# A change to a kernel

A Trainium2 kernel in raw Bass. Each change is traced through the code before it is run; then its result is given, and at the end why.

## The inputs

From the reference program:

~~~python
D_MODEL = 1024
BATCH = 1
SEQ = 1024
DEPTH = 1
HEAD_DIM = D_MODEL // 16
ATTN_HEADS = 8
ATTN_KV_HEADS = 2
ATTN_GROUP = ATTN_HEADS // ATTN_KV_HEADS
ATTN_WIDTH = ATTN_HEADS * HEAD_DIM
KV_WIDTH = ATTN_KV_HEADS * HEAD_DIM
WINDOW = 128
BLOCK = 128
ROPE_THETA = 10000.0
POOL_WINDOWS = (2, 4, 8, 16)
POOL_GROUPS = 4
POOL_WIDTH = D_MODEL - ATTN_WIDTH
POOL_CH = POOL_WIDTH // POOL_GROUPS
MIX_WIDTH = ATTN_WIDTH + POOL_WIDTH
IN_WIDTH = ATTN_WIDTH + 2 * KV_WIDTH + POOL_WIDTH
PEER_HEADS = 8
PEER_N_KEYS = 128
PEER_N_EXPERTS = PEER_N_KEYS * PEER_N_KEYS
PEER_TOPK = 16
PEER_QDIM = 256
PEER_HALF = PEER_QDIM // 2
PEER_CHUNK = 128
DEEPNORM_ALPHA = (2.0 * DEPTH) ** 0.25
DEEPNORM_BETA = (8.0 * DEPTH) ** -0.25
LN_EPS = 1e-5
kernel_name = "hybrid_swa_sink_pool_peer_deepnorm_adaln"
_drawn_inputs = setup_inputs
def setup_inputs(seed: int = 0) -> dict:
    key = jax.random.key(seed)
    ks = jax.random.split(key, 20)
    def nrm(k, shape, s):
        return jax.random.normal(k, shape, jnp.float32) * s
    col_scale = jnp.concatenate([
        jnp.ones((ATTN_WIDTH + KV_WIDTH,), jnp.float32),
        jnp.full((KV_WIDTH + POOL_WIDTH,), DEEPNORM_BETA, jnp.float32)])
    return {
        "x": nrm(ks[0], (BATCH, SEQ, D_MODEL), 1.0),
        "c": nrm(ks[1], (BATCH, D_MODEL), 1.0),
        "w_ada": nrm(ks[2], (DEPTH, D_MODEL, 6 * D_MODEL), 0.1 * D_MODEL ** -0.5),
        "b_ada": nrm(ks[3], (DEPTH, 6 * D_MODEL), 0.02),
        "w_in": nrm(ks[4], (DEPTH, D_MODEL, IN_WIDTH), D_MODEL ** -0.5) * col_scale,
        "attn_sinks": nrm(ks[5], (DEPTH, ATTN_HEADS), 1.0),
        "w_pool": nrm(ks[6], (DEPTH, POOL_GROUPS, POOL_CH, POOL_CH), POOL_CH ** -0.5),
        "pool_scale": 1.0 + nrm(ks[7], (DEPTH, POOL_WIDTH), 0.02),
        "w_out": nrm(ks[8], (DEPTH, MIX_WIDTH, D_MODEL), DEEPNORM_BETA * MIX_WIDTH ** -0.5),
        "ln1_g": 1.0 + nrm(ks[9], (DEPTH, D_MODEL), 0.02),
        "ln1_b": nrm(ks[10], (DEPTH, D_MODEL), 0.02),
        "w_pq": nrm(ks[11], (DEPTH, D_MODEL, PEER_HEADS * PEER_QDIM), D_MODEL ** -0.5),
        "peer_k1": nrm(ks[12], (DEPTH, PEER_N_KEYS, PEER_HALF), PEER_HALF ** -0.5),
        "peer_k2": nrm(ks[13], (DEPTH, PEER_N_KEYS, PEER_HALF), PEER_HALF ** -0.5),
        "peer_u": nrm(ks[14], (DEPTH, PEER_N_EXPERTS, D_MODEL), D_MODEL ** -0.5),
        "peer_v": nrm(ks[15], (DEPTH, PEER_N_EXPERTS, D_MODEL), DEEPNORM_BETA),
        "ln2_g": 1.0 + nrm(ks[16], (DEPTH, D_MODEL), 0.02),
        "ln2_b": nrm(ks[17], (DEPTH, D_MODEL), 0.02),
    }
def setup_inputs(seed=0):
    import zlib
    import numpy as np
    out = dict(_drawn_inputs(seed))
    spreads = {}
    factors = {'attn_sinks': 8.0, 'pool_scale': 3.447, 'ln2_g': 2.86, 'ln2_b': 2.874}
    for name, (base, spread) in spreads.items():
        noise = np.random.default_rng([zlib.crc32(name.encode()), seed]).standard_normal(out[name].shape)
        drawn = base * np.exp(spread * noise) if base else spread * noise
        out[name] = __import__('jax').numpy.asarray(drawn.astype(out[name].dtype))
    for name, factor in factors.items():
        out[name] = (out[name] * factor).astype(out[name].dtype)
    return out
~~~

## The kernel

This version passes the check below. Parts that the changes do not touch are left out, as marked.

~~~python
from contextlib import ExitStack
import concourse.bass as bass
from concourse import mybir
ALU = mybir.AluOpType
ACT = mybir.ActivationFunctionType
AX = mybir.AxisListType
F32 = mybir.dt.float32
F32R = mybir.dt.float32r
BF16 = mybir.dt.bfloat16
U32 = mybir.dt.uint32
P = 128
D = 1024
DC = D // P
SEQ = 1024
TILES = SEQ // P
HD = 64
HALF = HD // 2
HEADS, KV_HEADS = 8, 2
QW, KVW = HEADS * HD, KV_HEADS * HD
POOLS = (2, 4, 8, 16)
PG = len(POOLS)
PW = D - QW
PEER_HEADS, KEYS, TOPK = 8, 128, 16
NQ = 2 * PEER_HEADS
EXPERTS = KEYS * KEYS
ALPHA = 2.0 ** 0.25
EPS = 1e-5
NEG = -1e30
LOWEST = -3.0e38
NB = 512
RECTS = ((0, 2, 16), (2, 8, 5), (8, 16, 1))
CAND = sum((a1 - a0) * w for a0, a1, w in RECTS)
ROW_START = [sum((min(a, a1) - a0) * w for a0, a1, w in RECTS if a > a0) for a in range(TOPK)]
NTH = TOPK - 1
HALF_T = 64
PIECES = SEQ // HALF_T
C_IDENT = 0
C_IOTA = C_IDENT + P
C_START = C_IOTA + P
C_DSTART = C_START + NTH
C_WIDTH = C_DSTART + NTH
M_MASK = 0
M_BAND = M_MASK + 4 * P
M_COS = M_BAND + PG * 3 * P
M_SIN = M_COS + TILES * HALF
M_WIDTH = M_SIN + TILES * HALF
class Chain:
    def __init__(self, eng, sem):
        self.eng, self.sem, self.n = eng, sem, 0
    def step(self, ins):
        ins.then_inc(self.sem, 1)
        self.n += 1
    def wait(self):
        self.eng.wait_ge(self.sem, self.n)
    def link(self, ins):
        self.step(ins)
        self.wait()
    def clear(self):
        self.wait()
        self.eng.sem_clear(self.sem)
        self.n = 0
def modulation(nc, d, keep):
    CH = 6 * D // NB
    RING = 3
    with ExitStack() as ctx:
        sb = lambda n, s, t=F32: ctx.enter_context(nc.sbuf_tensor(n, s, t))
        sem = lambda n: ctx.enter_context(nc.semaphore(n))
        c_col = sb("c_col", [P, DC])
        c_act = sb("c_act", [P, DC])
        c_rep = sb("c_rep", [P, DC, P])
        ones = sb("ones", [1, P])
        bias = sb("bias", [1, RING, NB])
        wada = sb("wada", [P, RING, DC, NB])
        pool_row = sb("pool_row", [PG, P])
        ps = [ctx.enter_context(nc.psum_tensor(f"ps_mod{i}", [P, NB], F32)) for i in range(2)]
        ps_turn = ctx.enter_context(nc.psum_tensor("ps_turn", [P, PG], F32))
        c_in, const_in, silu_done = sem("c_in"), sem("const_in"), sem("silu_done")
        ones_set, rep_ready = sem("ones_set"), sem("rep_ready")
        w_in = [sem(f"wada_in{i}") for i in range(RING)]
        mod_sum, mod_out = sem("mod_sum"), sem("mod_out")
        gate2_out, turned = sem("gate2_out"), sem("pool_turned")
        pool_ready, rows_in = sem("pool_ready"), sem("ada_rows_in")
        block = ctx.enter_context(nc.Block())
        w_view = d["w_ada"].rearrange("a (p j) n -> (a p) j n", j=DC)
        @block.sync
        def _(sp):
            sp.dma_start(c_col[:, :], d["c"].rearrange("a (p j) -> (a p) j", j=DC)).then_inc(c_in, 16)
            for n in range(CH):
                if n >= RING:
                    sp.wait_ge(mod_sum, n - RING + 1)
# ... lines 91 to 97 stand in the diff
        @block.gpsimd
        def _(pool):
            nc.gpsimd.memset(ones[:, :], 1.0).then_inc(ones_set, 1)
        @block.scalar
        def _(act):
            act.dma_start(keep["const"][:, :], d["const"]).then_inc(const_in, 16)
            act.dma_start(keep["mix_const"][:, :], d["mix_const"]).then_inc(keep["mix_in"], 16)
            act.dma_start(pool_row[:, :], d["pool_scale"].rearrange("a (g p) -> (a g) p", p=P)).then_inc(rows_in, 16)
            act.wait_ge(c_in, 16)
            nc.scalar.activation(c_act[:, :], c_col[:, :], ACT.Silu).then_inc(silu_done, 1)
        @block.tensor
        def _(pe):
            pe.wait_ge(const_in, 16)
            pe.wait_ge(rows_in, 16)
            nc.tensor.transpose(ps_turn[:, 0:PG], pool_row[:, :], keep["const"][0:PG, 0:PG]).then_inc(turned, 1)
            pe.wait_ge(rep_ready, 1)
            pe.wait_ge(ones_set, 1)
            for n in range(CH):
                pe.wait_ge(w_in[n % RING], 32 * (n // RING + 1))
                if n >= 2:
                    pe.wait_ge(mod_out, n - 1)
                for j in range(DC):
                    nc.tensor.matmul(ps[n % 2][:, :], c_rep[:, j, :], wada[:, n % RING, j, :], start=(j == 0), stop=False)
                nc.tensor.matmul(ps[n % 2][:, :], ones[:, :], bias[:, n % RING, :],
                                 start=False, stop=True).then_inc(mod_sum, 1)
        @block.vector
        def _(dve):
            dve.wait_ge(silu_done, 1)
            for j in range(DC):
                last = nc.vector.tensor_copy(c_rep[:, j, :], c_act[:, j:j + 1].to_broadcast([P, P]))
            last.then_inc(rep_ready, 1)
            dve.wait_ge(turned, 1)
            nc.vector.tensor_copy(keep["pool_col"][:, :], ps_turn[:, :]).then_inc(pool_ready, 1)
            for n in range(CH):
                dve.wait_ge(mod_sum, n + 1)
                kind = n * NB // D
# ... lines 134 to 143 stand in the diff
        sem = lambda n: ctx.enter_context(nc.semaphore(n))
        ps = lambda n, w: ctx.enter_context(nc.psum_tensor(n, [P, w], F32))
        const, mix_const, mod, h2T = keep["const"], keep["mix_const"], keep["mod"], keep["h2T"]
        ident = const[:, C_IDENT:C_IDENT + P]
        w_in, w_out = keep["w_in"], keep["w_out"]
        w_pool = sb("w_pool", [P, PG, P])
        ln_g, ln_b = sb("ln1_gain", [P, D]), sb("ln1_bias", [P, D])
        sink = sb("sink", [P, HEADS])
        xt, xr = sb("x_tile", [P, D]), sb("x_residual", [P, D])
        h, hT = sb("h_tile", [P, D]), sb("hT", [P, DC, P])
        rot_a, rot_b = sb("rot_a", [P, 10 * HD]), sb("rot_b", [P, 10 * HD])
        qk = sb("qk", [P, 10 * HD])
        qT, kT = sb("qT", [P, 4, P]), sb("kT", [P, 2, P])
        v, pin = sb("v", [P, 2, KVW]), sb("pool_in", [P, 2, PW])
        s = sb("scores", [P, 2, 4, 2 * P])
        pT = sb("probsT", [P, 8, P])
        small = sb("small", [P, 5, HEADS])
        pooledT = rot_a[:, 0:PW]
        mixT = sb("mixT", [P, DC, P])
        y, h2 = sb("y", [P, D]), sb("h2", [P, D])
        stats, mv, rstd = sb("stats", [P, 2, 6]), sb("mean_var", [P, 2]), sb("rstd", [P, 2])
        power = sb("power", [P, 1])
        ps_t, ps_p, ps_s, ps_o = ps("ps_t", 2 * NB), ps("ps_p", 3 * NB), ps("ps_s", 2 * NB), ps("ps_o", NB)
        w_ready, x_in, xr_in, x1_out = sem("mix_rows_in"), sem("x_in"), sem("xr_in"), sem("x1_out")
        zeroed = sem("zeroed")
        h_ready, h_turned, hT_ready, proj_done = sem("h_ready"), sem("h_turned"), sem("hT_ready"), sem("proj_done")
        rope_done, qk_turned, qkT_ready, vp_ready = sem("rope_done"), sem("qk_turned"), sem("qkT_ready"), sem("vp_ready")
        scores_done, s_ready, negm_ready, exp_done = sem("scores_done"), sem("s_ready"), sem("negm_ready"), sem("exp_done")
        rden_ready, probs_ready, pT_done, pT_ready = sem("rden_ready"), sem("probs_ready"), sem("pT_done"), sem("pT_ready")
        pv_done, mixa_ready, pooled_done, pooledT_ready = sem("pv_done"), sem("mixa_ready"), sem("pooled_done"), sem("pooledT_ready")
        y_done, mixb_ready, out_done, out_taken, res_done = (
            sem("y_done"), sem("mixb_ready"), sem("out_done"), sem("out_taken"), sem("res_done"))
        var_ready, rstd_ready, x1_ready, h2_ready = sem("var_ready"), sem("rstd_ready"), sem("x1_ready"), sem("h2_ready")
        h2_turned, h2T_ready = sem("h2_turned"), sem("h2T_ready")
        dve_chain, pool_chain = sem("dve_chain1"), sem("pool_chain1")
        block = ctx.enter_context(nc.Block())
        x_view = d["x"].rearrange("a (t p) n -> (a t) p n", p=P)
        def over_tiles(eng, body):
            body(0)
            body(1)
            with eng.Fori(2, TILES - 1) as i:
                body(i)
            body(TILES - 1)
        first = lambda i: isinstance(i, int) and i == 0
        final_tile = lambda i: isinstance(i, int) and i == TILES - 1
        @block.sync
        def _(sp):
            sp.dma_start(xt[:, :], x_view[0]).then_inc(x_in, 16)
            def store_x1(i):
# ... lines 193 to 204 stand in the diff
            store_x1(TILES - 1)
            sp.wait_ge(x1_out, 16 * TILES)
        @block.gpsimd
        def _(pool):
            nc.gpsimd.memset(kT[:, 0, :], 0.0).then_inc(zeroed, 1)
            nc.gpsimd.memset(v[:, 0, :], 0.0).then_inc(zeroed, 1)
            nc.gpsimd.memset(pin[:, 0, :], 0.0).then_inc(zeroed, 1)
            nc.gpsimd.memset(power[:, :], -0.5).then_inc(zeroed, 1)
            chain = Chain(pool, pool_chain)
            def make_h(i):
                pool.wait_ge(x_in, 16 * i + 16)
                if at_least(i, 1):
                    pool.wait_ge(h_turned, i)
                chain.link(nc.gpsimd.tensor_tensor(h[:, :], xt[:, :], mod[:, 1, :], ALU.mult))
                nc.gpsimd.tensor_tensor(h[:, :], h[:, :], mod[:, 0, :], ALU.add).then_inc(h_ready, 1)
                chain.clear()
            def make_h2(i):
                pool.wait_ge(var_ready, i + 1)
                nc.gpsimd.tensor_tensor(rstd[:, 0:1], rstd[:, 1:2], power[:, :], ALU.pow).then_inc(rstd_ready, 1)
                if at_least(i, 1):
                    pool.wait_ge(h2_turned, i)
                pool.wait_ge(x1_ready, i + 1)
                chain.link(nc.gpsimd.tensor_tensor(h2[:, :], y[:, :], mod[:, 4, :], ALU.mult))
                nc.gpsimd.tensor_tensor(h2[:, :], h2[:, :], mod[:, 3, :], ALU.add).then_inc(h2_ready, 1)
                chain.clear()
            def body(i):
                if not final_tile(i):
                    make_h(i + 1)
                if not first(i):
                    make_h2(i - 1)
            make_h(0)
            over_tiles(pool, body)
            make_h2(TILES - 1)
        @block.scalar
        def _(act):
            for dst, name in ((ln_g, "ln1_g"), (ln_b, "ln1_b")):
                act.dma_start(dst[:, :], d[name].to_broadcast([P, D])).then_inc(w_ready, 16)
            act.dma_start(sink[:, :], d["attn_sinks"].to_broadcast([P, HEADS])).then_inc(w_ready, 16)
            act.dma_start(w_pool[:, :, :], d["w_pool"].rearrange("a g p n -> (a p) g n")).then_inc(w_ready, 16)
            def take_hT(i):
                act.wait_ge(h_turned, i + 1)
                nc.scalar.activation(hT[:, :, :], ps_t[:, :].rearrange("p (j t) -> p j t", t=P), ACT.Copy).then_inc(hT_ready, 1)
            def take_values(i):
                act.wait_ge(proj_done, i + 1)
                nc.scalar.activation(pin[:, 1, :], ps_p[:, 2 * NB:3 * NB], ACT.Copy)
                act.wait_ge(rope_done, i + 1)
                nc.scalar.activation(v[:, 1, :], ps_p[:, QW + KVW:QW + 2 * KVW], ACT.Copy).then_inc(vp_ready, 1)
            def take_h2T(i):
                act.wait_ge(h2_turned, i + 1)
                nc.scalar.activation(h2T[:, :, bass.ds(i * P, P)], ps_t[:, :].rearrange("p (j t) -> p j t", t=P), ACT.Copy).then_inc(h2T_ready, 1)
            def body(i):
# ... lines 256 to 261 stand in the diff
                    act.wait_ge(negm_ready, 2 * i + r + 1)
                    for n in range(4):
                        hd = 4 * r + n
                        nc.scalar.activation(s[:, r, n, :], s[:, r, n, :], ACT.Exp, bias=small[:, 1, hd:hd + 1],
                                             accum_out=small[:, 2, hd:hd + 1])
                    last = nc.scalar.activation(small[:, 3, 4 * r:4 * r + 4], small[:, 3, 4 * r:4 * r + 4], ACT.Exp)
                    last.then_inc(exp_done, 1)
                for r in range(2):
                    act.wait_ge(exp_done, 2 * i + r + 1)
                    act.wait_ge(rden_ready, 2 * i + r + 1)
                    for n in range(4):
                        hd = 4 * r + n
# ... lines 274 to 287 stand in the diff
                    nc.scalar.activation(pin[:, 0, :], pin[:, 1, :], ACT.Copy).then_inc(moved, 1)
                    act.wait_ge(moved, i + 1)
                    take_values(i + 1)
            moved = ctx.enter_context(nc.semaphore("block_moved"))
            take_hT(0)
            take_values(0)
            over_tiles(act, body)
            take_h2T(TILES - 1)
# ... lines 296 to 310 stand in the diff
                for at, src, width in ((0, 0, QW), (QW, QW, 2 * KVW), (2 * NB, QW + 2 * KVW, PW)):
                    for j in range(DC):
                        last = nc.tensor.matmul(ps_p[:, at:at + width], hT[:, j, :], w_in[:, j, src:src + width],
                                                start=(j == 0), stop=(j == DC - 1))
# ... lines 315 to 320 stand in the diff
            def body(i):
                pe.wait_ge(rope_done, i + 1)
# ... lines 323 to 329 stand in the diff
                pe.wait_ge(vp_ready, i + 1)
                for g in range(PG):
                    own = M_BAND + (3 * g + (0 if first(i) else 1)) * P
                    prev = M_BAND + (3 * g + 2) * P
                    out = ps_o[:, g * P:(g + 1) * P]
                    nc.tensor.matmul(out, pin[:, 1, g * P:(g + 1) * P], mix_const[:, own:own + P], start=True, stop=False)
# ... lines 336 to 341 stand in the diff
                    for n in range(4):
                        last = nc.tensor.matmul(ps_s[:, n * 2 * P:(n + 1) * 2 * P], qT[HD * r:HD * r + HD, n, :],
                                                kT[HD * r:HD * r + HD, :, :], start=True, stop=True)
                    last.then_inc(scores_done, 1)
                score_round(0)
                pe.wait_ge(pooledT_ready, i + 1)
                for g in range(PG):
                    last = nc.tensor.matmul(ps_o[:, g * P:(g + 1) * P], w_pool[:, g, :],
                                            pooledT[:, g * P:(g + 1) * P], start=True, stop=True)
                last.then_inc(y_done, 1)
                pe.wait_ge(s_ready, 2 * i + 1)
# ... lines 353 to 369 stand in the diff
                        for k in range(2):
# ... lines 371 to 376 stand in the diff
                for half in range(2):
                    for j in range(DC):
# ... lines 379 to 384 stand in the diff
        @block.vector
        def _(dve):
# ... lines 387 to 393 stand in the diff
                cos = mix_const[:, bass.ds(i * HALF + M_COS, HALF)]
                sin = mix_const[:, bass.ds(i * HALF + M_SIN, HALF)]
                ra = rot_a[:, :].rearrange("p (n a c) -> p n a c", a=2, c=HALF)
                rb = rot_b[:, :].rearrange("p (n a c) -> p n a c", a=2, c=HALF)
                qk4 = qk[:, :].rearrange("p (n a c) -> p n a c", a=2, c=HALF)
                for a in range(2):
                    V.tensor_tensor(ra[:, :, a, :], src[:, :, a, :], cos.unsqueeze(1).to_broadcast([P, 10, HALF]), ALU.mult)
                    last = V.tensor_tensor(rb[:, :, a, :], src[:, :, 1 - a, :], sin.unsqueeze(1).to_broadcast([P, 10, HALF]), ALU.mult)
                chain.link(last)
                for a, op in ((0, ALU.subtract), (1, ALU.add)):
                    by_pair = lambda t: t[:, 0:HEADS, a, :].rearrange("p (g j) c -> p g j c", g=2)
                    V.tensor_tensor(qk4[:, 0:HEADS, a, :].rearrange("p (j g) c -> p g j c", g=2), by_pair(ra), by_pair(rb), op)
                    last = V.tensor_tensor(qk4[:, HEADS:, a, :], ra[:, HEADS:, a, :], rb[:, HEADS:, a, :], op)
                last.then_inc(rope_done, 1)
            def scores_and_max(i, r):
                hs = slice(4 * r, 4 * r + 4)
                dve.wait_ge(scores_done, 2 * i + r + 1)
                mask = mix_const[:, M_MASK:M_MASK + 2 * P] if first(i) else mix_const[:, M_MASK + 2 * P:M_MASK + 4 * P]
                V.scalar_tensor_tensor(s[:, r, :, :], ps_s[:, :].rearrange("p (n k) -> p n k", n=4), HD ** -0.5,
                                       mask.unsqueeze(1).to_broadcast([P, 4, 2 * P]), ALU.mult, ALU.add).then_inc(s_ready, 1)
                dve.wait_ge(s_ready, 2 * i + r + 1)
                chain.link(V.tensor_reduce(small[:, 0, hs], s[:, r, :, :], AX.X, ALU.max))
                chain.link(V.tensor_tensor(small[:, 0, hs], small[:, 0, hs], sink[:, hs], ALU.max))
                V.tensor_tensor(small[:, 3, hs], sink[:, hs], small[:, 0, hs], ALU.subtract)
                V.tensor_scalar(small[:, 1, hs], small[:, 0, hs], -1.0, None, ALU.mult).then_inc(negm_ready, 1)
            def denominators(i, r):
                hs = slice(4 * r, 4 * r + 4)
                dve.wait_ge(exp_done, 2 * i + r + 1)
                chain.link(V.tensor_tensor(small[:, 0, hs], small[:, 2, hs], small[:, 3, hs], ALU.add))
                V.reciprocal(small[:, 4, hs], small[:, 0, hs]).then_inc(rden_ready, 1)
            def norm_stats(i):
                dve.wait_ge(res_done, i + 1)
                V.bn_stats(stats[:, 0, :], y[:, 0:NB])
                chain.link(V.bn_stats(stats[:, 1, :], y[:, NB:D]))
                chain.link(V.bn_aggr(mv[:, :], stats[:, :, :]))
                V.tensor_scalar_add(rstd[:, 1:2], mv[:, 1:2], EPS).then_inc(var_ready, 1)
                chain.step(V.scalar_tensor_tensor(y[:, :], y[:, :], mv[:, 0:1], ln_g[:, :], ALU.subtract, ALU.mult))
            def norm_apply(i):
                chain.wait()
                dve.wait_ge(rstd_ready, i + 1)
                V.scalar_tensor_tensor(y[:, :], y[:, :], rstd[:, 0:1], ln_b[:, :], ALU.mult, ALU.add).then_inc(x1_ready, 1)
            def residual(i):
                dve.wait_ge(out_done, i + 1)
                if at_least(i, 1):
                    dve.wait_ge(x1_out, 16 * i)
                V.tensor_tensor(y[:, :], ps_s[:, :], mod[:, 2, :], ALU.mult).then_inc(out_taken, 1)
                dve.wait_ge(out_taken, i + 1)
                dve.wait_ge(xr_in, 16 * i + 16)
# ... lines 442 to 449 stand in the diff
                                keep["pool_col"][:, :].unsqueeze(2).to_broadcast([P, PG, P]), ALU.mult).then_inc(mixb_ready, 1)
                if not first(i):
                    norm_stats(i - 1)
                denominators(i, 0)
                denominators(i, 1)
                if not first(i):
                    norm_apply(i - 1)
                if not final_tile(i):
                    rope(i + 1)
                residual(i)
                chain.clear()
            rope(0)
            over_tiles(dve, body)
            norm_stats(TILES - 1)
            norm_apply(TILES - 1)
def in_pairs(eng, count, body, straight=1):
    for n in range(2 * straight):
        body(n, n % 2)
    with eng.Fori(straight, count // 2 - 1) as m:
        body(2 * m, 0)
        body(2 * m + 1, 1)
    body(count - 2, 0)
    body(count - 1, 1)
def at_least(n, k):
    return not isinstance(n, int) or n >= k
def one(view, n):
    if isinstance(n, int):
        return view[:, n]
    return view[:, bass.ds(n, 1)].rearrange("p m j n -> p (m j) n")
def queries(nc, d, keep):
    with ExitStack() as ctx:
        sb = lambda n, s, t=F32: ctx.enter_context(nc.sbuf_tensor(n, s, t))
        sem = lambda n: ctx.enter_context(nc.semaphore(n))
        ps = lambda n, w: ctx.enter_context(nc.psum_tensor(n, [P, w], F32))
        const, h2T, h_part = keep["const"], keep["h2T"], (keep["h_hi"], keep["h_lo"])
        ident = const[:, C_IDENT:C_IDENT + P]
        k_rows, keysT = sb("key_rows", [P, 2, P]), sb("keysT", [P, 2, P])
        w_raw = sb("wq_raw", [P, 2, DC, P])
        w_part = (sb("wq_hi", [P, 2, DC, P], F32R), sb("wq_lo", [P, 2, DC, P], F32R))
        qT = sb("queriesT", [P, 2, SEQ])
        score = sb("score_rows", [P, 2, TILES, P])
        ps_q = [ps(f"ps_q{e}", 2 * NB) for e in range(2)]
        ps_s = [ps(f"ps_s{e}", 2 * NB) for e in range(2)]
        keys_in, keys_turned, keysT_ready = sem("keys_in"), sem("keys_turned"), sem("keysT_ready")
        hi_ready, lo_ready = sem("h2_hi_ready"), sem("h2_lo_ready")
        w_in = [sem(f"wq_in{e}") for e in range(2)]
        whi_ready, wlo_ready = sem("wq_hi_ready"), sem("wq_lo_ready")
        q_done, qT_ready, s_done, s_ready = sem("q_done"), sem("qT_ready"), sem("s_done"), sem("s_rows_ready")
        stored = [sem(f"scores_stored{e}") for e in range(2)]
        block = ctx.enter_context(nc.Block())
        w_view = d["w_pq"].rearrange("a (j p) (m n) -> (a p) m j n", p=P, n=P)
        s_view = d["scores_keep"].rearrange("t p (m k) -> p m t k", k=KEYS)
        @block.sync
        def _(sp):
            sp.dma_start(k_rows[:, 0, :], d["peer_k1"].rearrange("a k c -> (a k) c")).then_inc(keys_in, 16)
            sp.dma_start(k_rows[:, 1, :], d["peer_k2"].rearrange("a k c -> (a k) c")).then_inc(keys_in, 16)
            def body(n, e):
                if at_least(n, 2):
                    sp.wait_ge(wlo_ready, n - 1)
                sp.dma_start(w_raw[:, e, :, :], one(w_view, n)).then_inc(w_in[e], 16)
            in_pairs(sp, NQ, body)
        @block.gpsimd
        def _(pool):
            def body(n, e):
                pool.wait_ge(s_ready, n + 1)
                pool.wait_ge(keys_in, 32)
                pool.dma_start(one(s_view, n), score[:, e, :, :]).then_inc(stored[e], 16)
            in_pairs(pool, NQ, body)
            for e in range(2):
                pool.wait_ge(stored[e], 16 * PEER_HEADS)
        @block.scalar
        def _(act):
            def w_hi(n, e):
                act.wait_ge(w_in[e], 8 * (n - e) + 16)
                if at_least(n, 2):
                    act.wait_ge(q_done, n - 1)
                nc.scalar.activation(w_part[0][:, e, :, :], w_raw[:, e, :, :], ACT.Copy).then_inc(whi_ready, 1)
            def body(n, e):
                if not isinstance(n, int) or n < NQ - 1:
                    w_hi(n + 1, 1 - e)
                act.wait_ge(q_done, n + 1)
                if at_least(n, 2):
                    act.wait_ge(s_done, n - 1)
                nc.scalar.activation(qT[:, e, :], ps_q[e][:, :], ACT.Copy).then_inc(qT_ready, 1)
            act.wait_ge(keys_turned, 1)
            nc.scalar.activation(keysT[:, :, :], ps_s[0][:, 0:2 * P].rearrange("p (a k) -> p a k", a=2), ACT.Copy).then_inc(keysT_ready, 1)
            w_hi(0, 0)
            for j in range(DC):
                nc.scalar.activation(h_part[0][:, j, :], h2T[:, j, :], ACT.Copy).then_inc(hi_ready, 1)
            in_pairs(act, NQ, body)
        @block.tensor
        def _(pe):
# ... lines 542 to 546 left out
            def key_scores(n, e):
                pe.wait_ge(qT_ready, n + 1)
                if at_least(n, 2):
# ... lines 550 to 553 left out
            def body(n, e):
# ... lines 555 to 558 left out
                if at_least(n, 2):
                    pe.wait_ge(qT_ready, n - 1)
                for half in range(2):
                    k = 0
                    for a, b in ((0, 0), (1, 0), (0, 1)):
                        if fresh and half == 0 and a == 1:
                            pe.wait_ge(wlo_ready, 1)
                        for j in range(DC):
                            if fresh and half == 0 and (a, b) != (1, 0):
                                pe.wait_ge(hi_ready if b == 0 else lo_ready, j + 1)
                            last = nc.tensor.matmul(ps_q[e][:, half * NB:(half + 1) * NB], w_part[a][:, e, j, :],
                                                    h_part[b][:, j, half * NB:(half + 1) * NB], start=(k == 0), stop=(k == 3 * DC - 1))
# ... lines 571 to 577 left out
        def _(dve):
            V = nc.vector
            def w_lo(n, e):
                dve.wait_ge(whi_ready, n + 1)
                if at_least(n, 2):
                    dve.wait_ge(q_done, n - 1)
                V.tensor_tensor(w_part[1][:, e, :, :], w_raw[:, e, :, :], w_part[0][:, e, :, :].bitcast(F32), ALU.subtract).then_inc(wlo_ready, 1)
            def rows_out(n, e):
                dve.wait_ge(s_done, n + 1)
                if at_least(n, 2):
                    dve.wait_ge(stored[e], 8 * (n - e))
                V.tensor_copy(score[:, e, :, :], ps_s[e][:, :].rearrange("p (t k) -> p t k", k=P)).then_inc(s_ready, 1)
            def body(n, e):
                if not isinstance(n, int) or n < NQ - 1:
                    w_lo(n + 1, 1 - e)
                if at_least(n, 1):
                    rows_out(n - 1, 1 - e)
            w_lo(0, 0)
            for j in range(DC):
# ... lines 597 to 600 left out
def routing(nc, d, keep):
# ... lines 602 to 606 left out
    with ExitStack() as ctx:
        sb = lambda n, s, t=F32: ctx.enter_context(nc.sbuf_tensor(n, s, t))
        sem = lambda n: ctx.enter_context(nc.semaphore(n))
        ps = lambda n, w: ctx.enter_context(nc.psum_tensor(n, [P, w], F32))
        const, h_part = keep["const"], (keep["h_hi"], keep["h_lo"])
# ... lines 612 to 614 left out
        gates = [keep["h2T"][:, :, :].rearrange("p j n -> p (j n)").rearrange("p (k t) -> p k t", t=HALF_T),
# ... lines 616 to 643 left out
        uT = (sb("uT_hi", [P, 2, DC, P], F32R), sb("uT_lo", [P, 2, DC, P], F32R))
        hid = sb("hid", [P, 2, SEQ])
        ps_u, ps_g = ps("ps_u", 2 * NB), ps("ps_gate", 2 * NB)
        ps_h = [ps(f"ps_h{e}", 2 * NB) for e in range(2)]
# ... lines 648 to 703 left out
        def _(pool):
            def load_scores(i):
                pool.dma_start(sc[:, :, :].rearrange("p n k -> p (n k)"), d["scores_keep"][i]).then_inc(scores_in, 16)
            def gate_unit(tile, unit):
                slot = unit % 2
                n = tile * UNITS + unit
                if at_least(n, 2):
# ... lines 711 to 727 left out
        def _(act):
            def u_hi(e, step, fresh=False):
                act.wait_ge(u_turned, step + 1)
                nc.scalar.activation(uT[0][:, e, :, :], ps_u[:, :].rearrange("p (j k) -> p j k", k=P), ACT.Copy).then_inc(uhi_ready, 1)
            def lo_rows(tile, unit):
                slot = unit % 2
                act.wait_ge(same_ready, tile * UNITS + unit + 1)
                for t in range(UNIT):
                    tok = slice(unit * UNIT + t, unit * UNIT + t + 1)
                    last = nc.scalar.activation(hot2[:, slot, t, 1, :], same[:, slot, t, :], ACT.Copy, scale=gate_part[1][:, tok])
                last.then_inc(lo_hot_ready, 1)
            def pair(i, c, step0, tile, units, unit0):
# ... lines 740 to 742 left out
                for e in range(2):
# ... lines 744 to 752 left out
                    if at_least(step, 2):
# ... lines 754 to 767 left out
            def take_routes(i):
                act.wait_ge(route_turned, i + 1)
                nc.scalar.activation(routeT[:, :, :], ps_g[:, 0:3 * P].rearrange("p (n t) -> p n t", t=P), ACT.Copy).then_inc(routeT_ready, 1)
# ... lines 771 to 774 left out
        def _(pe):
            def turn(e, step):
                pe.wait_ge(u_in[e], 8 * (step - e) + 16)
                if at_least(step, 1):
                    pe.wait_ge(ulo_ready, step)
                for j in range(DC):
                    last = nc.tensor.transpose(ps_u[:, j * P:(j + 1) * P], u_raw[:, e, j * P:(j + 1) * P], ident)
                last.then_inc(u_turned, 1)
            def hidden(e, step, quarter):
                half = quarter // 2
                if quarter == 0:
                    pe.wait_ge(ulo_ready, step + 1)
                    if at_least(step, 2):
                        pe.wait_ge(gelu_done, step - 1)
                products = [(a, b, j) for a, b in ((0, 0), (0, 1), (1, 0)) for j in range(DC)]
                for n in range(quarter % 2 * len(products) // 2, (quarter % 2 + 1) * len(products) // 2):
                    a, b, j = products[n]
                    last = nc.tensor.matmul(ps_h[e][:, half * NB:(half + 1) * NB], uT[a][:, e, j, :],
                                            h_part[b][:, j, half * NB:(half + 1) * NB],
# ... lines 794 to 796 left out
            def gate_unit(tile, unit):
# ... lines 798 to 801 left out
                for t in range(UNIT):
                    if t % (UNIT // FILLS) == 0 and at_least(n, 1):
# ... lines 804 to 821 left out
            def turn_routes(i):
                pe.wait_ge(route_ready, i + 1)
                if at_least(i, 1):
# ... lines 825 to 832 left out
        def _(dve):
# ... lines 834 to 941 left out
            def hot_rows(tile, unit):
# ... lines 943 to 945 left out
                if at_least(n, 2):
# ... lines 947 to 954 left out
            def take_gates(tile, unit):
                half, n = unit // (UNITS // 2), tile * UNITS + unit
                if unit % (UNITS // 2) == 0 and at_least(tile, 1):
                    dve.wait_ge(stored[half], 16 * tile)
                for f in range(FILLS):
                    dve.wait_ge(gate_done, FILLS * n + f + 1)
                    at = (unit * UNIT + f * UNIT // FILLS) % HALF_T
                    sums = ps_g[:, f * NB:(f + 1) * NB].rearrange("p (t a k) -> p k t a", a=2, k=KEYS)
# ... lines 963 to 997 left out
def outputs(nc, d, keep):
    G4 = 4
    GROUPS = KEYS // G4
    with ExitStack() as ctx:
        sb = lambda n, s, t=F32: ctx.enter_context(nc.sbuf_tensor(n, s, t))
        sem = lambda n: ctx.enter_context(nc.semaphore(n))
        ps = lambda n, w: ctx.enter_context(nc.psum_tensor(n, [P, w], F32))
        acc = keep["acc"]
# ... lines 1006 to 1010 left out
        ps_a = [ps(f"ps_a{e}", 2 * NB) for e in range(2)]
        ps_y = [ps(f"ps_y{b}", NB) for b in range(4)]
# ... lines 1013 to 1036 left out
        def _(sp):
            def body(g, slot):
                for e in range(G4):
                    step, raw, pr = G4 * g + e, e % 2, e // 2
                    if at_least(step, 2):
                        sp.wait_ge(gated, step - 1)
                    sp.dma_start(hid[:, raw, :], one2(hid_view, step)).then_inc(h_in[raw], 16)
                    if e % 2 == 0:
                        if at_least(g, 1):
# ... lines 1046 to 1048 left out
                    if at_least(step, 2):
# ... lines 1050 to 1084 left out
        def _(act):
            def body(g, slot):
                for e in range(G4):
                    step, raw = G4 * g + e, e % 2
                    act.wait_ge(v_in[raw], 16 * (2 * g + e // 2) + 16)
                    if at_least(g, 2) and e == 0:
                        act.wait_ge(y_done, (g - 1) * YP)
                    nc.scalar.activation(v_part[0][:, slot, e, :], v_raw[:, raw, :], ACT.Copy).then_inc(vhi_ready, 1)
                    act.wait_ge(gated, step + 1)
                    nc.scalar.activation(a_part[0][:, slot, e, :], ps_a[raw][:, :], ACT.Copy).then_inc(ahi_ready, 1)
            in_pairs(act, GROUPS, body)
            act.wait_ge(alo_ready, KEYS)
            for n in range(TILES + 1):
                if n < TILES:
# ... lines 1099 to 1101 left out
                    nc.scalar.activation(ps_a[n % 2][:, :], x1_rows[n // 2][:, n % 2, :], ACT.Copy, scale=ALPHA).then_inc(x1_scaled, 1)
                if n:
# ... lines 1104 to 1106 left out
                    nc.scalar.activation(acc[:, t, :], acc[:, t, :], ACT.Copy, scale=rstd[:, t, 0:1]).then_inc(scaled, 1)
        @block.tensor
        def _(pe):
            def body(g, slot):
                pe.wait_ge(alo_ready, G4 * g + G4)
                pe.wait_ge(vlo_ready, G4 * g + G4)
                for t in range(TILES):
                    if t >= 2 or at_least(g, 1):
                        pe.wait_ge(y_added, g * YP + 2 * t - 2)
                    for half in range(2):
                        n = 0
                        for e in range(G4):
                            for a, b in ((0, 0), (0, 1), (1, 0)):
                                last = nc.tensor.matmul(ps_y[(2 * t + half) % 4][:, :], a_part[a][:, slot, e, t * P:(t + 1) * P],
                                                        v_part[b][:, slot, e, half * NB:(half + 1) * NB],
# ... lines 1122 to 1126 left out
        def _(dve):
            V = nc.vector
            def add_out(g, q):
                t, half = q // 2, q % 2
                dve.wait_ge(y_done, g * YP + q + 1)
                if q == 0 and at_least(g, 1):
                    dve.wait_ge(y_added, g * YP)
                dst = acc[:, t, half * NB:(half + 1) * NB]
                if at_least(g, 1):
# ... lines 1136 to 1138 left out
            def body(g, slot):
                for e in range(G4):
# ... lines 1141 to 1143 left out
                    if at_least(step, 2):
# ... lines 1145 to 1147 left out
                    for q in range(BESIDE[e], BESIDE[e + 1]):
                        if at_least(g, 1):
# ... lines 1150 to 1152 left out
                for q in range(BESIDE[G4], YP):
                    if at_least(g, 1):
                        add_out(g - 1, q)
            chain = Chain(dve, dve_chain)
            def norm(t):
# ... lines 1158 to 1161 left out
                V.bn_stats(stats[:, t, 0, :], z[:, 0:NB])
                chain.link(V.bn_stats(stats[:, t, 1, :], z[:, NB:D]))
# ... lines 1164 to 1179 left out
def build(nc, d):
# ... lines 1181 to 1185 left out
    keep = {}
    with ExitStack() as ctx:
        sb = lambda n, s, t=F32: ctx.enter_context(nc.sbuf_tensor(n, s, t))
        keep["h2T"] = keep["acc"] = sb("h2T_then_sums", [P, DC, SEQ])
        with nc.sbuf_tensor("const", [P, C_WIDTH], F32) as const:
            keep["const"] = const
            with ExitStack() as mix:
                msb = lambda n, s: mix.enter_context(nc.sbuf_tensor(n, s, F32))
                keep["mod"], keep["pool_col"] = msb("mod", [P, 6, D]), msb("pool_col", [P, PG])
                keep["w_in"], keep["w_out"] = msb("w_in", [P, DC, QW + 2 * KVW + PW]), msb("w_out", [P, DC, D])
                keep["mix_const"] = msb("mix_const", [P, M_WIDTH])
                keep["mix_in"] = mix.enter_context(nc.semaphore("mix_weights_in"))
                modulation(nc, d, keep)
                mixing(nc, d, keep)
            with nc.sbuf_tensor("h_hi", [P, DC, SEQ], F32R) as h_hi, nc.sbuf_tensor("h_lo", [P, DC, SEQ], F32R) as h_lo:
                keep["h_hi"], keep["h_lo"] = h_hi, h_lo
                queries(nc, d, keep)
                routing(nc, d, keep)
        outputs(nc, d, keep)
_INS = ['x', 'c', 'w_ada', 'b_ada', 'w_in', 'attn_sinks', 'w_pool', 'pool_scale', 'w_out', 'ln1_g', 'ln1_b',
        'w_pq', 'peer_k1', 'peer_k2', 'peer_u', 'peer_v', 'ln2_g', 'ln2_b']
def shape_constants():
# ... lines 1208 to 1216 left out
    for g, w in enumerate(POOLS):
        own = (s <= t) & (t - s < w)
        prev = t + P - s < w
        first = np.where(own, 1.0 / np.minimum(t + 1, w), 0.0) - (s == t)
        for n, band_of in enumerate((first, own / w - (s == t), prev / w)):
# ... lines 1222 to 1251 left out
~~~

## The check

Each version is built for the chip and then run in the instruction-level simulator with its race detector on. The run must end, and the outputs must be finite and agree with the reference within bounds. A version can fail by a data race, a semaphore race, a deadlock, NaN or inf, wrong values, a read of memory that it has not written, or a refusal by the build. The simulator fills memory that was never written with NaN and refuses most reads of bytes that still belong to an earlier tile. The race detector takes semaphore waits and drains, with what follows from them, as order. Queue order serves between TensorE's matmuls and transposes, except in the row-tile case below; on another engine it does not order a compute instruction's write after an earlier compute instruction's read, whatever the distance. It also counts as data races, when nothing orders them, two engines on one PSUM bank and 32-partition quadrant, reads included; two matmuls from different row tiles of one tiling mode into one bank and quadrant; and two Pool instructions in which different Q7 cores both read or both write the same 16 partitions, the cores being counted from each operand's start partition. A wait on an engine's compute instruction covers its earlier compute instructions. Most reads of SBUF or PSUM bytes last written under another tensor's name are refused, padding included.

## Change 1, to the kernel above

~~~diff
--- before.py
+++ after.py
@@ -91,7 +91,8 @@
                 sp.dma_start(wada[:, n % RING, :, :],
                              w_view[:, :, n * NB:(n + 1) * NB]).then_inc(w_in[n % RING], 16)
                 sp.dma_start(bias[:, n % RING, :], d["b_ada"][:, n * NB:(n + 1) * NB]).then_inc(w_in[n % RING], 16)
-            load_mix_weights(sp, d, keep)
+                if n >= RING and n - RING < DC:
+                    load_mix_weights(sp, d, keep, n - RING)
             sp.wait_ge(mod_out, CH)
             sp.dma_start(d["gate2_keep"], keep["mod"][:, 5, :]).then_inc(gate2_out, 16)
             sp.wait_ge(gate2_out, 16)
@@ -134,10 +135,9 @@
                 one = 0.0 if kind in (0, 3) else 1.0
                 at = (n * NB) % D
                 nc.vector.tensor_scalar_add(keep["mod"][:, kind, at:at + NB], ps[n % 2][:, :], one).then_inc(mod_out, 1)
-def load_mix_weights(sp, d, keep):
-    ready = keep["mix_in"]
-    sp.dma_start(keep["w_in"][:, :, :], d["w_in"].rearrange("a (j p) n -> (a p) j n", p=P)).then_inc(ready, 16)
-    sp.dma_start(keep["w_out"][:, :, :], d["w_out"].rearrange("a (j p) n -> (a p) j n", p=P)).then_inc(ready, 16)
+def load_mix_weights(sp, d, keep, j):
+    for name in ("w_in", "w_out"):
+        sp.dma_start(keep[name][:, j, :], d[name].rearrange("a (j p) n -> (a p) j n", p=P)[:, j, :]).then_inc(keep["mix_in"], 16)
 def mixing(nc, d, keep):
     with ExitStack() as ctx:
         sb = lambda n, s, t=F32: ctx.enter_context(nc.sbuf_tensor(n, s, t))
@@ -193,12 +193,12 @@
                 sp.wait_ge(x1_ready, i + 1)
                 sp.dma_start(d["x1_keep"][i], y[:, :]).then_inc(x1_out, 16)
             def body(i):
+                if not final_tile(i):
+                    sp.wait_ge(h_ready, i + 1)
+                    sp.dma_start(xt[:, :], x_view[i + 1]).then_inc(x_in, 16)
                 if not first(i):
                     sp.wait_ge(res_done, i)
                 sp.dma_start(xr[:, :], x_view[i]).then_inc(xr_in, 16)
-                if not final_tile(i):
-                    sp.wait_ge(h_ready, i + 1)
-                    sp.dma_start(xt[:, :], x_view[i + 1]).then_inc(x_in, 16)
                 if not first(i):
                     store_x1(i - 1)
             over_tiles(sp, body)
@@ -256,6 +256,8 @@
                 act.wait_ge(qk_turned, i + 1)
                 nc.scalar.activation(qT[:, :, :], ps_t[:, 0:4 * P].rearrange("p (j t) -> p j t", t=P), ACT.Copy)
                 nc.scalar.activation(kT[:, 1, :], ps_t[:, 4 * P:5 * P], ACT.Copy).then_inc(qkT_ready, 1)
+                act.wait_ge(pooled_done, i + 1)
+                nc.scalar.activation(pooledT[:, :], ps_o[:, :], ACT.Copy).then_inc(pooledT_ready, 1)
                 if not final_tile(i):
                     take_hT(i + 1)
                 for r in range(2):
@@ -274,14 +276,17 @@
                         last = nc.scalar.activation(s[:, r, n, :], s[:, r, n, :], ACT.Copy, scale=small[:, 4, hd:hd + 1])
                     last.then_inc(probs_ready, 1)
                 for r in range(2):
-                    act.wait_ge(pT_done, 2 * i + r + 1)
-                    if r or not first(i):
-                        act.wait_ge(pv_done, 2 * i + r)
-                    nc.scalar.activation(pT[:, :, :], ps_t[:, :].rearrange("p (j t) -> p j t", t=P), ACT.Copy).then_inc(pT_ready, 1)
+                    for f in range(2):
+                        n = 4 * i + 2 * r + f
+                        act.wait_ge(pT_done, n + 1)
+                        if r or not first(i):
+                            act.wait_ge(pv_done, n - 1)
+                        nc.scalar.activation(pT[:, 4 * f:4 * f + 4, :], ps_t[:, f * NB:(f + 1) * NB].rearrange("p (j t) -> p j t", t=P),
+                                             ACT.Copy).then_inc(pT_ready, 1)
+                act.wait_ge(pv_done, 4 * i + 4)
+                nc.scalar.activation(mixT[:, 0:4, :], ps_o[:, :].rearrange("p (j t) -> p j t", t=P), ACT.Copy).then_inc(mixa_ready, 1)
                 if not first(i):
                     take_h2T(i - 1)
-                act.wait_ge(pv_done, 2 * i + 2)
-                nc.scalar.activation(mixT[:, 0:4, :], ps_o[:, :].rearrange("p (j t) -> p j t", t=P), ACT.Copy).then_inc(mixa_ready, 1)
                 if not final_tile(i):
                     nc.scalar.activation(kT[:, 0, :], kT[:, 1, :], ACT.Copy)
                     nc.scalar.activation(v[:, 0, :], v[:, 1, :], ACT.Copy)
@@ -296,15 +301,16 @@
         @block.tensor
         def _(pe):
             pe.wait_ge(zeroed, 4)
-            pe.wait_ge(keep["mix_in"], 48)
+            pe.wait_ge(keep["mix_in"], 16 * (1 + 2 * DC))
             pe.wait_ge(w_ready, 64)
-            def project(i):
+            def turn_h(i):
                 pe.wait_ge(h_ready, i + 1)
                 if at_least(i, 1):
                     pe.wait_ge(qkT_ready, i)
                 for j in range(DC):
                     last = nc.tensor.transpose(ps_t[:, j * P:(j + 1) * P], h[:, j * P:(j + 1) * P], ident)
                 last.then_inc(h_turned, 1)
+            def project(i):
                 if at_least(i, 1):
                     pe.wait_ge(vp_ready, i)
                 pe.wait_ge(hT_ready, i + 1)
@@ -315,6 +321,8 @@
                 last.then_inc(proj_done, 1)
             def turn_h2(i):
                 pe.wait_ge(h2_ready, i + 1)
+                if at_least(i, 1):
+                    pe.wait_ge(h2T_ready, i)
                 for j in range(DC):
                     last = nc.tensor.transpose(ps_t[:, j * P:(j + 1) * P], h2[:, j * P:(j + 1) * P], ident)
                 last.then_inc(h2_turned, 1)
@@ -323,7 +331,7 @@
                 if at_least(i, 2):
                     pe.wait_ge(h2T_ready, i - 1)
                 elif i == 1:
-                    pe.wait_ge(pT_ready, 2)
+                    pe.wait_ge(pT_ready, 4)
                 for j in range(4):
                     nc.tensor.transpose(ps_t[:, j * P:(j + 1) * P], qk[:, j * P:(j + 1) * P], ident)
                 nc.tensor.transpose(ps_t[:, 4 * P:5 * P], qk[:, QW:QW + KVW], ident).then_inc(qk_turned, 1)
@@ -336,6 +344,8 @@
                     last = nc.tensor.matmul(out, pin[:, 0, g * P:(g + 1) * P], mix_const[:, prev:prev + P], start=False, stop=True)
                 last.then_inc(pooled_done, 1)
                 pe.wait_ge(qkT_ready, i + 1)
+                if not final_tile(i):
+                    turn_h(i + 1)
                 if not first(i):
                     pe.wait_ge(out_taken, i)
                 def score_round(r):
@@ -353,17 +363,15 @@
                 score_round(1)
                 if not final_tile(i):
                     project(i + 1)
-                for r in range(2):
-                    pe.wait_ge(probs_ready, 2 * i + r + 1)
-                    if r:
-                        pe.wait_ge(pT_ready, 2 * i + 1)
-                    for n in range(8):
+                def turn_probs(r, f):
+                    if f == 0:
+                        pe.wait_ge(probs_ready, 2 * i + r + 1)
+                    for n in range(4 * f, 4 * f + 4):
                         last = nc.tensor.transpose(ps_t[:, n * P:(n + 1) * P], s[:, r, n // 2, (n % 2) * P:(n % 2 + 1) * P], ident)
                     last.then_inc(pT_done, 1)
-                    if r == 0:
-                        pe.wait_ge(mixb_ready, i + 1)
-                    pe.wait_ge(pT_ready, 2 * i + r + 1)
-                    for n in range(4):
+                def mix_values(r, f):
+                    pe.wait_ge(pT_ready, 4 * i + 2 * r + f + 1)
+                    for n in range(2 * f, 2 * f + 2):
                         hd = 4 * r + n
                         at = HD * (hd % 2)
                         out = ps_o[at:at + HD, (hd // 2) * P:(hd // 2 + 1) * P]
@@ -371,6 +379,15 @@
                             last = nc.tensor.matmul(out, v[:, k, r * HD:(r + 1) * HD], pT[:, 2 * n + k, :],
                                                     start=(k == 0), stop=(k == 1))
                     last.then_inc(pv_done, 1)
+                turn_probs(0, 0)
+                turn_probs(0, 1)
+                pe.wait_ge(mixb_ready, i + 1)
+                mix_values(0, 0)
+                turn_probs(1, 0)
+                mix_values(0, 1)
+                turn_probs(1, 1)
+                mix_values(1, 0)
+                mix_values(1, 1)
                 if not first(i):
                     turn_h2(i - 1)
                 pe.wait_ge(mixa_ready, i + 1)
@@ -379,6 +396,7 @@
                         last = nc.tensor.matmul(ps_s[:, half * NB:(half + 1) * NB], mixT[:, j, :],
                                                 w_out[:, j, half * NB:(half + 1) * NB], start=(j == 0), stop=(j == DC - 1))
                 last.then_inc(out_done, 1)
+            turn_h(0)
             project(0)
             over_tiles(pe, body)
             turn_h2(TILES - 1)
@@ -387,7 +405,7 @@
             chain = Chain(dve, dve_chain)
             V = nc.vector
             dve.wait_ge(w_ready, 64)
-            dve.wait_ge(keep["mix_in"], 48)
+            dve.wait_ge(keep["mix_in"], 16 * (1 + 2 * DC))
             def rope(i):
                 dve.wait_ge(proj_done, i + 1)
                 src = ps_p[:, 0:10 * HD].rearrange("p (n a c) -> p n a c", a=2, c=HALF)
@@ -442,8 +460,6 @@
                 V.scalar_tensor_tensor(y[:, :], xr[:, :], ALPHA, y[:, :], ALU.mult, ALU.add).then_inc(res_done, 1)
             def body(i):
                 scores_and_max(i, 0)
-                dve.wait_ge(pooled_done, i + 1)
-                V.tensor_copy(pooledT[:, :], ps_o[:, :]).then_inc(pooledT_ready, 1)
                 scores_and_max(i, 1)
                 dve.wait_ge(y_done, i + 1)
                 V.tensor_tensor(mixT[:, 4:8, :], ps_o[:, :].rearrange("p (g t) -> p g t", g=PG),
~~~

### Trace

1. Hunks in order.
- Sync in `modulation`: 16 per-chunk weight loads, issued at n = 3..10, increment `mix_in`.
- `load_mix_weights`: one j slice each of `w_in` and `w_out`.
- Sync in `mixing`: the `xt` load moves ahead of the `xr` load.
- ACT: it takes over the `pooledT` copy (`ps_o` to `rot_a[:, 0:512]`).
- ACT: `pT` is copied in halves, with `pT_done`, `pT_ready` and `pv_done` counting four per tile. `mixT[:, 0:4]` now precedes `take_h2T`.
- PE: `mix_in` threshold 272, `project` split into `turn_h` and `project`, `turn_h2` gains a wait, the i == 1 wait becomes 4, `turn_h(i + 1)` moves before the scores, probs and values interleave by halves, and `turn_h(0)` goes in the prologue.
- DVE: threshold 272, and the `pooledT` copy goes.

2. Weight loads. CH = 6*1024/512 = 12, so n runs 0..11 and `n - RING` takes 0..7 for n = 3..10: all eight chunks, once each. `keep[name][:, j, :]` is [128, width] against the same shape from DRAM, and both tensors have 1024 rows. Increments: one `mix_const` DMA plus 16 make 17*16 = 272 = `16 * (1 + 2 * DC)`. The Trainium skill's DMA page warns that DMAs in flight sharing a semaphore make partial counts meaningless. Both printed waits ask for the full total, so only one set of increments meets them. The targets are allocated in `build`, outside `modulation`, so being in flight across the blocks harms nothing.

3. Sync order. Can the earlier `xt` load overwrite a live tile? `sp.wait_ge(h_ready, i + 1)` follows Pool's second op for tile i, which comes after the linked read of `xt`. Pool also waited for x_in 16i+16 first, so one load counts at a time. Body 0: h_ready 1, load tile 1, then `xr` 0. Middle, i = 3: h_ready 4, load tile 4; res_done 3, load `xr` 3; store 2. Last, i = 7: no `xt`, res_done 7, `xr` 7, store 6. `xr` keeps its res_done wait. No cycle: h_ready i+1 comes from `make_h(i)` in Pool body i-1, which needs nothing from sync body i.

4. `pooledT` on ACT. It aliases `rot_a`. Does DVE still read `rot_a` for rope(i)? PE waits rope_done i+1 before the pooled matmuls, and ACT waits `pooled_done, i + 1`, so rope's reads are finished. Does rope(i+1) overwrite it too early? DVE waits `y_done, i + 1` before it, and the y matmuls wait `pooledT_ready, i + 1`. Closed in both directions, under one tensor name. Bank `ps_o`: PE writes it next only after pooledT_ready, DVE reads it after y_done, and PE's value products wait mixb_ready. ACT and DVE therefore never meet there.

5. Removed DVE wait. Did other DVE accesses lean on pooled_done? Round 1 uses other columns of `small` and s[:, 1], guarded by scores_done 2i+2. The `mixT[:, 4:8]` write follows y_done, a PE instruction later than the previous output matmuls. `qk` is rewritten in rope(i+1), after y_done i+1, which covers the qk transposes. Nothing is exposed.

6. `turn_h(i + 1)` early. It writes both banks of `ps_t`. The last reader is ACT's qT/kT copy, whose qkT_ready i+1 PE waits on just before. The `h` data need h_ready i+2, made by `make_h(i + 1)` at the head of Pool body i. Pool must first finish `make_h2(i - 2)`, which needs x1_ready i-1 and h2_turned i-2. Those come from DVE body i-1, before rope(i), and PE body i-2. x_in for tile i+1 needs sync past store i-2, with x1_ready i-1. All are behind PE's position, so no cycle. Example i = 3: h_ready 5, x_in 80, x1_ready 2, h2_turned 1.

7. ACT `take_hT(i + 1)` waits h_turned i+2 and overwrites `hT`; PE's project(i) matmuls precede those transposes, so they are covered. Then `project(i + 1)` waits hT_ready i+2, so `turn_probs(0, 0)` finds `ps_t` read out. In tile 7 there is no turn_h, and the qkT_ready 8 wait has already freed `ps_t`. Prologue: turn_h(0), hT_ready 1 in project(0), then the qk transposes: ordered.

8. Halves, i = 0. PE emits pT_done 1 (bank 0) and 2 (bank 1). ACT reads bank 0 while PE writes bank 1: different banks, allowed. mix(0,0) waits pT_ready 1 and gives pv_done 1. turn_probs(1,0) then overwrites bank 0, whose read is done, while ACT may read bank 1. mix(0,1) waits pT_ready 2, so turn_probs(1,1) may write bank 1. mix(1,0) waits 3 and mix(1,1) waits 4. ACT n = 2 waits pT_done 3 and pv_done 1; n = 3 waits 4 and 2.

9. Is `pv_done, n - 1` enough? Half f at count n replaces the data read by mix number n-2 (zero-based), whose increment brings the count to n-1. mix(r, f) reads `pT[:, 2*n+k]` with n in 2f..2f+1, indices 4f..4f+3, which is exactly that half. i = 3, r = 0, f = 0: n = 12, wait 11, and mix 10 gave 11. Last, i = 7, n = 31: pT_done 32, pv_done 30. For tile 0, r = 0, nothing was read before.

10. Deadlock among the halves: ACT n = 2 needs pv_done 4i+1, which needs mixb_ready i+1. DVE issues that after both score rounds and y_done. Neither needs `pT`. PE has passed both score rounds before `turn_probs`. Closed.

11. `take_h2T` later than mixT. PE reaches `turn_h2(i - 1)` after mix(1,1) waited pT_ready 4i+4, so `ps_t` is free. ACT waits pv_done 4i+4, copies mixT, then waits h2_turned i. PE next waits mixa_ready i+1, already copied first. Could the next qk transposes hit `ps_t` during take_h2T? Body i >= 2 waits h2T_ready i-1, the copy made in body i-1; body 1 waits pT_ready 4, body 0's last. After tile 7, turn_h2(7) follows take_h2T(6) only by the new wait `h2T_ready, 7`. It is present.

12. Other ACT effects. kT[:, 0], v[:, 0] and pin[:, 0] are rewritten after pv_done 4i+4, which covers PE's reads; `moved` still guards their sources. `ps_o` for the next pooled matmuls is freed by mixa_ready i+1, waited on by PE before the output matmuls. `y` is overwritten by residual(i) after out_done i+1, later than PE's h2_ready i wait, so Pool's read of `y` is complete.

13. Row tiles. The score rounds use K = 64 at partitions 0 and 64 into `ps_s`; `s_ready, 2 * i + 1` still stands between them. The value products contract over 128 partitions, with outputs in two column tiles; their k = 0, 1 groups stay adjacent, so start flags do not clear an open group. Lines 336 to 341 of the old file are partly left out, but the `pooled_done` hunk context prints the closing matmul.

14. Weighing: every changed count matches its increments at first, middle and last tiles, and no fault was found. The riskiest new access is ACT's write into `rot_a` as `pooledT`, closed by `pooled_done` behind rope_done and by y_done before the next rope. Next is turn_h2(7) over `ps_t`, closed by the added h2T_ready wait. The forecast is a pass.

Verdict before the run: it passes the check (chance of passing: 91 in 100).

### Result

The version passed the check.

## Why change 1 passed

A near version failed with a data race:

~~~text
PsumBankConflict: PSUM bank conflict (core 0): PE WRITE(ps_t) and the earlier Activation READ(ps_t) both use PSUM bank 0, partitions 0-31, and nothing orders them: the earlier instruction is Activation instruction #268 and engine PE is only synchronized with Activation instructions through #267.
Prior Instruction I-691 : ACT Activation wait:S[h2_turned]>=7 out=[dt.float32@h2T_then_sums_set+768:[[8192, 128], [1024, 8], [1, 128]]] in=[dt.float32@ps_t_set:[[1024, 128], [1, 1024]], 0, 1, 0] func=ActivationFunctionType.Copy  update:S[h2T_ready]++1
[cut]
~~~

From that version to this one:

~~~diff
--- before.py
+++ after.py
@@ -322,4 +322,6 @@
             def turn_h2(i):
                 pe.wait_ge(h2_ready, i + 1)
+                if at_least(i, 1):
+                    pe.wait_ge(h2T_ready, i)
                 for j in range(DC):
                     last = nc.tensor.transpose(ps_t[:, j * P:(j + 1) * P], h2[:, j * P:(j + 1) * P], ident)
~~~

The easiest place to break is the tail of `ps_t`. ACT now issues the `mixT[:, 0:4]` copy, with `mixa_ready`, before `take_h2T(i - 1)`. In the old order `mixa_ready` came after that copy, so PE's `pe.wait_ge(mixa_ready, i + 1)` also covered ACT's read of `ps_t`. Now it does not.

Inside the loop another wait takes over. Body i >= 2 waits `h2T_ready, i - 1` before its qk transposes. After tile 7 there is no further body: `turn_h2(TILES - 1)` writes `ps_t` straight after the output matmuls, while `take_h2T(6)` may still read it. The added `pe.wait_ge(h2T_ready, i)` with i = 7 orders them, since `take_h2T(6)` makes the seventh increment.

The near version lacks only this wait. Its message names ACT's read with `h2_turned` >= 7 and output offset 768 = 6 * 128, which is `take_h2T(6)`. PE was synchronized only through Activation #267, and the read is #268. The message does not show the id of the PE write, but the line that removes the race stands only in `turn_h2`, and the calls inside the loop were already ordered, so it is a transpose of `turn_h2(TILES - 1)`. The rule that two engines on one PSUM bank and quadrant need an order comes from the message and from the Trainium skill's PSUM page.

The split probabilities hold too: half f at count n waits `pv_done, n - 1`, the count that the last reader of that half of `pT` leaves.

The trace in hindsight. The forecast was right. Step 11 decided it: it found that `turn_h2(7)` follows `take_h2T(6)` "only by the new wait", and the near version's race confirms exactly that. One remark is false: step 13 says that lines 336 to 341 of the old file are partly left out, but the hunk that starts at old line 336 prints all six of them. The conclusion of that step does not depend on it. The counts recompute: 17 * 16 = 272 for `mix_in`; n = 12 waits `pv_done` 11, and n = 31 waits 30. The closing weighing ranked this wait second, behind the `pooledT` write; the near run shows it to be a place where a single missing line fails. The pass settles the `rot_a` alias, the early `turn_h` and the halves for the checker; it settles nothing about a chip.

To carry over. When a copy that releases a PSUM tile moves behind another instruction's semaphore increment, list each later writer that relied on that increment, and check the call after the loop separately, because the next trip's wait does not exist there.
